# A change to a kernel

A Trainium2 kernel in raw Bass. Each change is traced through the code before it is run; then its result is given, and at the end why.

## The inputs

From the reference program:

~~~python
D_MODEL = 1024
BATCH = 1
SEQ = 1024
DEPTH = 2
GRID_W = 64
CTX_LEN = 256
N_MIXERS = 4
NORM_EPS = 1e-6
FNET_GROUPS = 4
ATTN_HEAD_DIM = 64
ATTN_Q_HEADS = D_MODEL // ATTN_HEAD_DIM
ATTN_KV_HEADS = 2
ATTN_GROUP = ATTN_Q_HEADS // ATTN_KV_HEADS
WINDOW = 128
ATTN_BLOCK = 128
ROPE_THETA = 10000.0
ROPE_PAIRS = ATTN_HEAD_DIM // 4
CONV_WIDTH = 31
GMLP_CHUNK = 128
GMLP_GROUPS = 4
GMLP_HALF = D_MODEL
D_FF = 4 * D_MODEL
kernel_name = 'hybrid_fourier_swa_conv_gmlp_prefix_dit'
_drawn_inputs = setup_inputs
def setup_inputs(seed: int = 0) -> dict:
    key = jax.random.key(seed)
    ks = iter(jax.random.split(key, 40))
    def nrm(shape, s):
        return jax.random.normal(next(ks), shape, jnp.float32) * s
    n_a, n_b, n_c, n_d = (len(range(m, DEPTH, N_MIXERS)) for m in range(N_MIXERS))
    D = D_MODEL
    qkv_w = (ATTN_Q_HEADS + 2 * ATTN_KV_HEADS) * ATTN_HEAD_DIM
    gd = GMLP_HALF // GMLP_GROUPS
    return {
        'x': nrm((BATCH, SEQ, D), 1.0),
        'c': nrm((BATCH, D), 1.0),
        'ctx': nrm((BATCH, CTX_LEN, D), 1.0),
        'c_ctx': nrm((D,), 1.0),
        'ada_w': nrm((DEPTH, D, 6 * D), 0.5 * D ** -0.5),
        'ada_b': nrm((DEPTH, 6 * D), 0.02),
        'norm1_g': 1.0 + nrm((DEPTH, D), 0.05),
        'norm2_g': 1.0 + nrm((DEPTH, D), 0.05),
        'mlp_w1': nrm((DEPTH, D, D_FF), D ** -0.5),
        'mlp_w2': nrm((DEPTH, D_FF, D), D_FF ** -0.5),
        'fnet_w': nrm((n_a, D, D), D ** -0.5),
        'fnet_b': nrm((n_a, D), 0.02),
        'attn_w_qkv': nrm((n_b, D, qkv_w), D ** -0.5),
        'attn_q_g': 1.0 + nrm((n_b, ATTN_HEAD_DIM), 0.05),
        'attn_k_g': 1.0 + nrm((n_b, ATTN_HEAD_DIM), 0.05),
        'attn_sink': nrm((n_b, ATTN_Q_HEADS), 0.5),
        'attn_w_o': nrm((n_b, D, D), D ** -0.5),
        'conv_w_in': nrm((n_c, D, 2 * D), D ** -0.5),
        'conv_b_in': nrm((n_c, 2 * D), 0.02),
        'conv_dw': nrm((n_c, CONV_WIDTH, D), CONV_WIDTH ** -0.5),
        'conv_dw_b': nrm((n_c, D), 0.02),
        'conv_ln_g': 1.0 + nrm((n_c, D), 0.05),
        'conv_ln_b': nrm((n_c, D), 0.02),
        'conv_w_out': nrm((n_c, D, D), D ** -0.5),
        'conv_b_out': nrm((n_c, D), 0.02),
        'gmlp_w_in': nrm((n_d, D, 2 * GMLP_HALF), D ** -0.5),
        'gmlp_b_in': nrm((n_d, 2 * GMLP_HALF), 0.02),
        'gmlp_ln_g': 1.0 + nrm((n_d, GMLP_HALF), 0.05),
        'gmlp_ln_b': nrm((n_d, GMLP_HALF), 0.02),
        'gmlp_w_s': nrm((n_d, GMLP_GROUPS, GMLP_CHUNK, GMLP_CHUNK), 0.5 * GMLP_CHUNK ** -0.5),
        'gmlp_b_s': 1.0 + nrm((n_d, GMLP_GROUPS, GMLP_CHUNK), 0.1),
        'gmlp_w_out': nrm((n_d, GMLP_HALF, D), GMLP_HALF ** -0.5),
    }
def setup_inputs(seed=0):
    import zlib
    import numpy as np
    out = dict(_drawn_inputs(seed))
    spreads = {}
    factors = {'ctx': 3.854,
     'norm1_g': 4.644,
     'fnet_b': 8.0,
     'attn_q_g': 8.0,
     'attn_k_g': 8.0,
     'attn_sink': 8.0}
    for name, (base, spread) in spreads.items():
        noise = np.random.default_rng([zlib.crc32(name.encode()), seed]).standard_normal(out[name].shape)
        drawn = base * np.exp(spread * noise) if base else spread * noise
        out[name] = __import__('jax').numpy.asarray(drawn.astype(out[name].dtype))
    for name, factor in factors.items():
        out[name] = (out[name] * factor).astype(out[name].dtype)
    return out
~~~

## The kernel

This version passes the check below. Parts that the changes do not touch are left out, as marked.

~~~python
import numpy as np
import concourse.bass as bass
from concourse import mybir
from contextlib import ExitStack
F32 = mybir.dt.float32
F32R = mybir.dt.float32r
ALU = mybir.AluOpType
ACT = mybir.ActivationFunctionType
AX = mybir.AxisListType
P = 128
D = 1024
KC = D // P
LAT, CTX = 1024, 256
T = LAT + CTX
NT = T // P
DEPTH = 2
DFF = 4 * D
EPS = 1e-6
HD = 64
HEADS, KVH = 16, 2
QB = LAT // P
KEYS = 3 * P + CTX
GW = 256
BIG = 1e30
PRE = 64
BLOCKS = [(0, 512), (512, 512), (1024, 256)]
V_N1, V_N2, V_ADAB, V_FB, V_C = 0, 16, 32, 128, 136
V_ALL = 152
PIECE = 512
SH1, SC1, G1, SH2, SC2, G2 = range(6)
def f32(ap):
    return ap.bitcast(F32)
def mm3(pe, out, lhs, rhs, first, last):
    (lh, ll), (rh, rl) = lhs, rhs
    pe.matmul(out, lh, rh, start=first, stop=False)
    pe.matmul(out, lh, rl, start=False, stop=False)
# ... lines 37 to 43 stand in the diff
        numbers = []
        def sem(name):
            s = held.enter_context(nc.semaphore(name))
            numbers.append(s.num)
            return s
        def recycle_semaphores():
            with nc.Block() as block:
                @block.gpsimd
                def _(pool):
                    pool.sem_clear(range(min(numbers), max(numbers) + 1))
            held.close()
            numbers.clear()
        def sb(name, shape, dt=F32, where=ctx):
            return where.enter_context(nc.sbuf_tensor(name, shape, dt))
        def banks(name, n, where):
            return [where.enter_context(nc.psum_tensor(f"{name}{i}", [P, 512], F32)) for i in range(n)]
        vec = sb("vec", [P, V_ALL])
        mod = sb("mod", [P, DEPTH, 6, KC, 2])
        g1b = sb("g1b", [P, KC, 2])
        svec = sb("svec", [P, KC, 2])
# ... lines 64 to 108 stand in the diff
                            act.wait_ge(s_ssq, t)
                        act.activation(xsq[:], xt[t % 2][:], ACT.Square, accum_out=ssq[:, t:t + 1]).then_inc(s_ssq, 1)
                        if t + 2 < NT:
# ... lines 112 to 118 stand in the diff
                def _(dve):
                    dve.wait_ge(s_e, 1)
                    dve.tensor_scalar_add(sig[:], sig[:], 1.0).then_inc(s_d, 1)
                    dve.wait_ge(s_d, 1)
                    dve.reciprocal(sig[:], sig[:]).then_inc(s_d, 1)
# ... lines 124 to 167 stand in the diff
        with ExitStack() as att:
            kh = sb("kh", [P, KVH, (QB + 4) * P], F32R, where=att)
            kl = sb("kl", [P, KVH, (QB + 4) * P], F32R, where=att)
            vs = sb("vs", [P, QB + 4, KVH, 2 * HD], F32R, where=att)
            qkv(nc, sem, sb, banks, wqkv, qkg, rope, ident, eps, nh, nl, qd, kh, kl, vs)
            attention(nc, sem, sb, banks, masks, sink, ident, qd, kh, kl, vs, nh, nl)
        ht = sb("ht1", [P, KC, LAT])
        attn_out(nc, sem, sb, banks, wo, park, mod, nh, nl, ht)
        mlp(nc, sem, sb, banks, 1, 2, w1, w2, mod, meanw, eps, nh, nl, ht)
        write_out(nc, sem, sb, banks, ident, ht, out)
def fnet_mix(nc, sem, sb, banks, x, ctxt, dft, rstd_tm, mod, nh, nl):
    GR = D // GW
    SETS = [([(0, 0)], 0, 0, 0), ([(1, 2)], 0, 256, 0), ([(2, 4), (3, 6)], 1, 0, 0), ([(0, 8)], 1, 256, 1)]
    FIXED = {0: 0, 3: 1}
    with ExitStack() as ph:
# ... lines 183 to 197 left out
        seq_ps, y_ps = banks("seq_ps", 4, ph), banks("y_ps", 3, ph)
# ... lines 199 to 204 left out
        cv = ctxt.rearrange("(n p) d -> p n d", p=P)
        with nc.Block() as block:
            @block.gpsimd
            def _(pool):
                for s in (s_xr, s_gl, s_seq, s_uvf, s_uvl, s_y, s_yt, s_yl):
                    pool.sem_inc(s, PRE)
            @block.sync
            def _(sp):
                for i in range(4):
                    if i:
                        sp.wait_ge(s_tl, i)
                    sp.dma_start(tabf[:], dft[i]).then_inc(s_tab, 16)
                with sp.Fori(0, GR) as g:
                    for i in range(2):
                        sp.wait_ge(s_xr, g * 2 + (PRE + i - 1))
                        col = bass.ds(g * GW + i * P, P)
                        sp.dma_start(xg[i][:, 0:QB, :], xv[:, :, col]).then_inc(s_x[i], 16)
                        sp.dma_start(xg[i][:, QB:NT, :], cv[:, :, col]).then_inc(s_x[i], 16)
            @block.scalar
            def _(act):
# ... lines 225 to 227 left out
                for v, n in ((0, LAT), (1, CTX)):
                    act.activation(sdc[:, :, v], mod[:, 0, SH1, :, v], ACT.Copy, scale=float(n)).then_inc(s_c, 1)
                with act.Fori(0, GR) as g:
                    act.wait_ge(s_gain, g + 1)
                    for i in range(2):
# ... lines 233 to 237 left out
                        for j, (_, b, off, v) in enumerate(SETS):
# ... lines 239 to 241 left out
                            act.activation(uvf[u % 2][:].rearrange("p a s -> p (a s)"), seq_ps[j][:], ACT.Copy,
                                           scale=gain[:, i, v:v + 1]).then_inc(s_uvf, 1)
# ... lines 244 to 248 left out
                    for m in range(2):
# ... lines 250 to 252 left out
                        act.activation(dst[:, 0::2, :], y_ps[0][:].rearrange("p (a s) -> p a s", a=2), ACT.Copy,
                                       scale=2.0 ** -9).then_inc(s_yh, 1)
# ... lines 255 to 259 left out
                        act.activation(dst[:, 3, :], yt[:, 256:512], ACT.Copy, scale=2.0 ** -9).then_inc(s_yh, 1)
                        act.wait_ge(s_y, g * 6 + (PRE + 3 * m + 3))
                        act.activation(chunk[:, LAT:T], y_ps[2][:, 0:256], ACT.Copy, scale=2.0 ** -8).then_inc(s_yh, 1)
            @block.vector
            def _(dve):
# ... lines 265 to 268 left out
                with dve.Fori(0, GR) as g:
                    dve.wait_ge(s_uvf, g * 8 + PRE)
                    dve.tensor_copy(gain[:], mod[:, 0, SC1, bass.ds(g * 2, 2), :]).then_inc(s_gain, 1)
                    for i in range(2):
                        dve.wait_ge(s_x[i], g * 32 + 32)
                        dve.wait_ge(s_gl, g * 2 + (PRE + i))
                        dve.tensor_tensor(xr[:].rearrange("p (n c) -> p n c", n=NT), xg[i][:],
                                          rstd_tm[:].rearrange("p (n c) -> p n c", c=1).to_broadcast([P, NT, P]),
                                          ALU.mult).then_inc(s_xr, 1)
                        dve.wait_ge(s_xr, g * 2 + (PRE + i + 1))
                        dve.tensor_tensor(sd[:], xr[:, 0:512], xr[:, 512:1024], ALU.add)
                        dve.tensor_tensor(xr[:, 512:1024], xr[:, 0:512], xr[:, 512:1024], ALU.subtract).then_inc(s_bf, 1)
                        dve.wait_ge(s_bf, g * 2 + (i + 1))
                        dve.tensor_tensor(xr[:, 0:256], sd[:, 0:256], sd[:, 256:512], ALU.add)
# ... lines 283 to 286 left out
                        for j, (_, b, off, v) in enumerate(SETS):
                            u = i * 4 + j
                            dve.wait_ge(s_uvf, g * 8 + (PRE + u + 1))
                            if j in FIXED:
                                c0 = uvf[u % 2][:, 0, 0:1]
                                dve.tensor_tensor(c0, c0, sdc[:, bass.ds(g * 2 + i, 1), v], ALU.add).then_inc(s_fix, 1)
# ... lines 293 to 295 left out
                    for m in range(2):
                        lo = nl[:, bass.ds(g * 2 + m, 1), :].rearrange("p a s -> p (a s)")
                        hi = f32(nh[:, bass.ds(g * 2 + m, 1), :]).rearrange("p a s -> p (a s)")
                        dlo, dhi = (a[:, 0:LAT].rearrange("p (s f) -> p f s", f=4) for a in (lo, hi))
                        dve.wait_ge(s_yh, g * 6 + (3 * m + 1))
                        dve.scalar_tensor_tensor(out=dlo[:, 0::2, :], in0=y_ps[0][:].rearrange("p (a s) -> p a s", a=2),
                                                 scalar=2.0 ** -9, in1=dhi[:, 0::2, :],
                                                 op0=ALU.mult, op1=ALU.subtract).then_inc(s_yl, 1)
                        dve.wait_ge(s_bt, g * 2 + (m + 1))
                        dve.wait_ge(s_yl, g * 6 + (PRE + 3 * m - 1))
                        dve.tensor_tensor(yt[:, 0:256], y_ps[1][:, 0:256], bt[:], ALU.add)
                        dve.tensor_tensor(yt[:, 256:512][:, ::-1], y_ps[1][:, 0:256], bt[:], ALU.subtract).then_inc(s_yt, 1)
                        dve.wait_ge(s_yh, g * 6 + (3 * m + 2))
                        dve.scalar_tensor_tensor(out=dlo[:, 1, :], in0=yt[:, 0:256], scalar=2.0 ** -9, in1=dhi[:, 1, :],
                                                 op0=ALU.mult, op1=ALU.subtract)
                        dve.scalar_tensor_tensor(out=dlo[:, 3, :], in0=yt[:, 256:512], scalar=2.0 ** -9,
                                                 in1=dhi[:, 3, :], op0=ALU.mult, op1=ALU.subtract).then_inc(s_yl, 1)
                        dve.wait_ge(s_yh, g * 6 + (3 * m + 3))
                        dve.scalar_tensor_tensor(out=lo[:, LAT:T], in0=y_ps[2][:, 0:256], scalar=2.0 ** -8,
                                                 in1=hi[:, LAT:T], op0=ALU.mult, op1=ALU.subtract).then_inc(s_yl, 1)
            @block.tensor
            def _(pe):
                pe.wait_ge(s_tl, 4)
                with pe.Fori(0, GR) as g:
                    for i in range(2):
                        pe.wait_ge(s_gl, g * 2 + (PRE + i + 1))
                        for j, (prods, b, off, v) in enumerate(SETS):
                            pe.wait_ge(s_uvf, g * 8 + (PRE + 4 * i + j - 3))
                            terms = [(tab, tile, kt) for tab, tile in prods for kt in range(2)]
                            for n, (tab, tile, kt) in enumerate(terms):
                                last = mm3(pe, seq_ps[j][:], (gh[i][:, tile + kt, :], gl[i][:, tile + kt, :]),
                                           (tabh[:, tab, kt, :], tabl[:, tab, kt, :]), n == 0, n == len(terms) - 1)
                            last.then_inc(s_seq, 1)
                    pe.wait_ge(s_uvl, g * 8 + (PRE + 8))
                    TERMS = [(cs, kt) for cs in range(2) for kt in range(2)]
                    for m in range(2):
# ... lines 332 to 335 left out
                            return uvh[:, b, kt, cs, lo:hi], uvl[:, b, kt, cs, lo:hi]
                        pe.wait_ge(s_yl, g * 6 + (PRE + 3 * m - 2))
                        for n, (cs, kt) in enumerate(TERMS):
                            last = mm3(pe, y_ps[0][:], tab(cs, kt), uv(0, kt, cs, 0, 512), n == 0, n == 3)
                        last.then_inc(s_y, 1)
                        pe.wait_ge(s_yt, g * 2 + (PRE + m))
                        for cs, kt in TERMS:
                            last = mm3(pe, y_ps[1][:, 256 * cs:256 * cs + 256], tab(cs, kt), uv(1, kt, cs, 0, 256),
                                       kt == 0, kt == 1)
                        last.then_inc(s_y, 1)
                        pe.wait_ge(s_yl, g * 6 + (PRE + 3 * m))
# ... lines 347 to 353 stand in the diff
        wh = [sb(f"fwh{i}", [P, KC, P], F32R, where=ph) for i in range(2)]
# ... lines 355 to 361 stand in the diff
        s_wh, s_wl, s_tr, s_eva, s_evd, s_o, s_yb, s_add = (sem(n) for n in (
            "o_wh", "o_wl", "o_tr", "o_ev_act", "o_ev_dve", "o_prod", "o_yb", "o_add"))
# ... lines 364 to 371 stand in the diff
                    if t >= 2:
                        sp.wait_ge(s_tr, 2 * (t - 1))
                    src = x[t * P:(t + 1) * P, :] if t < QB else ctxt[(t - QB) * P:(t - QB + 1) * P, :]
                    sp.dma_start(xt[t % 2][:], src).then_inc(s_x[t % 2], 16)
                with sp.Fori(0, KC // 2) as r:
                    for i in range(2):
                        sp.wait_ge(s_wl, r * 2 + (PRE + i - 1))
                        sp.dma_start(wf[i][:], fnet_w[bass.ds(r * 2 + i, 1)].rearrange("a p k n -> p (a k) n")).then_inc(s_w[i], 16)
            @block.scalar
            def _(act):
                for t in range(NT):
                    act.wait_ge(s_tr, 2 * t + 1)
                    act.activation(ht[:, 0:4, t * P:(t + 1) * P], tr_ps[2 * (t % 2)][:].rearrange("p (k c) -> p k c", k=4),
                                   ACT.Copy).then_inc(s_eva, 1)
                with act.Fori(0, KC // 2) as r:
                    act.wait_ge(s_gate, r + 1)
                    for i in range(2):
                        act.wait_ge(s_w[i], r * 16 + 16)
                        act.wait_ge(s_o, r * 6 + (PRE + 3 * i - 3))
                        act.activation(wh[i][:], wf[i][:], ACT.Copy).then_inc(s_wh, 1)
                        for b, (t0, n) in enumerate(BLOCKS):
                            act.wait_ge(s_o, r * 6 + (PRE + 3 * i + b + 1))
                            act.wait_ge(s_add, r * 6 + (PRE + 3 * i + b - 2))
                            v = int(t0 >= LAT)
                            act.activation(yb[b][:, 0:n], o_ps[b][:, 0:n], ACT.Identity, scale=gate[:, i, v:v + 1],
                                           bias=bias[:, i, v:v + 1]).then_inc(s_yb, 1)
            @block.vector
            def _(dve):
                for t in range(NT):
                    dve.wait_ge(s_tr, 2 * t + 2)
                    dve.tensor_copy(ht[:, 4:8, t * P:(t + 1) * P],
# ... lines 403 to 408 stand in the diff
                    dve.tensor_copy(bias[:], g1b[:, bass.ds(r * 2, 2), :]).then_inc(s_gate, 1)
                    for i in range(2):
                        dve.wait_ge(s_wh, r * 2 + (i + 1))
                        lo_part(dve, wl[i][:], wf[i][:], wh[i][:]).then_inc(s_wl, 1)
                        for b, (t0, n) in enumerate(BLOCKS):
# ... lines 414 to 419 stand in the diff
                    pe.wait_ge(s_x[t % 2], 16 * (t // 2 + 1))
                    if t >= 2:
                        pe.wait_ge(s_eva, t - 1)
                        pe.wait_ge(s_evd, t - 1)
                    for half in range(2):
                        for k in range(4):
                            kk = 4 * half + k
                            last = pe.transpose(tr_ps[2 * (t % 2) + half][:, k * P:(k + 1) * P],
                                                xt[t % 2][:, kk * P:(kk + 1) * P], ident[:])
                        last.then_inc(s_tr, 1)
                with pe.Fori(0, KC // 2) as r:
                    for i in range(2):
                        pe.wait_ge(s_wl, r * 2 + (PRE + i + 1))
                        for b, (t0, n) in enumerate(BLOCKS):
                            pe.wait_ge(s_yb, r * 6 + (PRE + 3 * i + b - 2))
                            for k in range(KC):
# ... lines 436 to 441 stand in the diff
    NB = nblocks
    N = f"l{layer}_"
    U1, U2 = 2 * NB, KC * NB
    with ExitStack() as ph:
        ah = sb(N + "ah", [P, 2, T], F32R, where=ph)
        al = sb(N + "al", [P, 2, T], F32R, where=ph)
        w1f, w2f = sb(N + "w1f", [P, KC, 2 * P], where=ph), sb(N + "w2f", [P, 2, D], where=ph)
        w1h, w2h = sb(N + "w1h", [P, KC, 2 * P], F32R, where=ph), sb(N + "w2h", [P, 2, D], F32R, where=ph)
        w1l, w2l = sb(N + "w1l", [P, KC, 2 * P], F32R, where=ph), sb(N + "w2l", [P, 2, D], F32R, where=ph)
        rel = [sb(f"{N}rel{i}", [P, 512], where=ph) for i in range(2)]
        sq = [sb(f"{N}sq{i}", [P, 512], where=ph) for i in range(2)]
        rb = sb(N + "rb", [P, 512], where=ph)
        z_ps, y_ps = banks(N + "z_ps", 2, ph), banks(N + "yy_ps", 4, ph)
        ms_ps = banks(N + "ms_ps", 2, ph)
        s_w1, s_w2 = sem(N + "w1"), sem(N + "w2")
        s_sq, s_ms, s_std, s_rb, s_t, s_n, s_nh, s_nl = (sem(N + n) for n in ("nsq", "nms", "nstd", "nrb", "nt", "nn", "nnh", "nnl"))
        s_w1h, s_w1l, s_w2h, s_w2l = (sem(N + n) for n in ("w1h", "w1l", "w2h", "w2l"))
        s_z, s_rel, s_ah, s_al, s_sqr, s_y, s_acc = (sem(N + n) for n in ("z", "rel", "ah", "al", "sqr", "y", "acc"))
        with nc.Block() as block:
            @block.sync
            def _(sp):
                with sp.Fori(0, PAIRS) as p:
                    sp.wait_ge(s_w1l, p + PRE)
                    sp.dma_start(w1f[:], w1[layer, bass.ds(p, 1)].rearrange("a p k n -> p (a k) n")).then_inc(s_w1, 16)
                    sp.wait_ge(s_w2l, p + PRE)
                    sp.dma_start(w2f[:], w2[layer, bass.ds(p * 2, 2)].rearrange("c p n -> p c n")).then_inc(s_w2, 16)
            @block.gpsimd
            def _(pool):
                for s in (s_w1l, s_w2l, s_z, s_rel, s_al, s_y, s_acc):
                    pool.sem_inc(s, PRE)
                with pool.Fori(0, PAIRS) as p:
# ... lines 473 to 477 left out
            def _(act):
                u = 0
                for b, (t0, n) in enumerate(TB):
                    for k in range(KC):
                        if b * KC + k >= 2:
                            act.wait_ge(s_ms, b * KC + k - 1)
                        act.activation(rel[k % 2][:, 0:n], ht[:, k, t0:t0 + n], ACT.Square).then_inc(s_sq, 1)
# ... lines 485 to 487 left out
                    act.activation(rb[:, 0:n], ms_ps[b % 2][:, 0:n], ACT.Sqrt, bias=eps[:]).then_inc(s_std, 1)
                    for k in range(KC):
                        v = int(t0 >= LAT)
                        act.wait_ge(s_t, u + 1)
                        act.activation(sq[k % 2][:, 0:n], sq[k % 2][:, 0:n], ACT.Identity, scale=mod[:, layer, SC2, k, v:v + 1],
                                       bias=mod[:, layer, SH2, k, v:v + 1]).then_inc(s_n, 1)
                        act.wait_ge(s_n, u + 1)
                        act.activation(nh[:, k, t0:t0 + n], sq[k % 2][:, 0:n], ACT.Copy).then_inc(s_nh, 1)
                        u += 1
                act.wait_ge(s_nl, u)
                with act.Fori(0, PAIRS) as p:
# ... lines 499 to 513 left out
            def _(dve):
                u = 0
                for b, (t0, n) in enumerate(TB):
                    dve.wait_ge(s_std, b + 1)
                    dve.reciprocal(rb[:, 0:n], rb[:, 0:n]).then_inc(s_rb, 1)
                    dve.wait_ge(s_rb, b + 1)
                    for k in range(KC):
                        if u >= 2:
                            dve.wait_ge(s_nl, u - 1)
                        dve.tensor_tensor(sq[k % 2][:, 0:n], ht[:, k, t0:t0 + n], rb[:, 0:n], ALU.mult).then_inc(s_t, 1)
                        if u >= 1:
# ... lines 525 to 527 left out
                            lo_part(dve, nl[:, pk, p0:p0 + pn], sq[pk % 2][:, 0:pn], nh[:, pk, p0:p0 + pn]).then_inc(s_nl, 1)
# ... lines 529 to 531 left out
                lo_part(dve, nl[:, KC - 1, p0:p0 + pn], sq[(KC - 1) % 2][:, 0:pn], nh[:, KC - 1, p0:p0 + pn]).then_inc(s_nl, 1)
                with dve.Fori(0, PAIRS) as p:
                    for c in range(2):
                        for b, (t0, n) in enumerate(TB):
                            u = c * NB + b
                            dve.wait_ge(s_rel, p * U1 + (PRE + u + 1))
                            dve.tensor_tensor(sq[u % 2][:, 0:n], rel[u % 2][:, 0:n], rel[u % 2][:, 0:n], ALU.mult).then_inc(s_sqr, 1)
# ... lines 539 to 542 left out
                    for b, (t0, n) in enumerate(TB):
                        for m in range(KC):
# ... lines 545 to 548 left out
                            dve.scalar_tensor_tensor(out=h, in0=y_ps[u % 4][:, 0:n], scalar=mod[:, layer, G2, m, v:v + 1], in1=h,
                                                     op0=ALU.mult, op1=ALU.add).then_inc(s_acc, 1)
            @block.tensor
            def _(pe):
                for b, (t0, n) in enumerate(TB):
                    if b >= 2:
                        pe.wait_ge(s_std, b - 1)
# ... lines 556 to 559 left out
                with pe.Fori(0, PAIRS) as p:
                    pe.wait_ge(s_w1l, p + (PRE + 1))
                    for c in range(2):
                        for b, (t0, n) in enumerate(TB):
                            u = c * NB + b
                            pe.wait_ge(s_rel, p * U1 + (PRE + u - 1))
                            for k in range(KC):
                                cols = slice(c * P, (c + 1) * P)
                                last = mm3(pe, z_ps[u % 2][:, 0:n], (w1h[:, k, cols], w1l[:, k, cols]),
                                           (nh[:, k, t0:t0 + n], nl[:, k, t0:t0 + n]), k == 0, k == KC - 1)
                            last.then_inc(s_z, 1)
                    pe.wait_ge(s_w2l, p + (PRE + 1))
                    for b, (t0, n) in enumerate(TB):
                        pe.wait_ge(s_al, p * U1 + (PRE + NB + b + 1))
                        for m in range(KC):
                            u = b * KC + m
                            pe.wait_ge(s_acc, p * U2 + (PRE + u - 3))
                            for c in range(2):
                                last = mm3(pe, y_ps[u % 4][:, 0:n], (w2h[:, c, m * P:(m + 1) * P], w2l[:, c, m * P:(m + 1) * P]),
                                           (ah[:, c, t0:t0 + n], al[:, c, t0:t0 + n]), c == 0, c == 1)
                            last.then_inc(s_y, 1)
def norm_out(nc, sem, sb, banks, layer, park, mod, meanw, eps, nh, nl, ht):
    with ExitStack() as ph:
# ... lines 583 to 586 left out
        s_park, s_sq, s_ms, s_std, s_rb, s_t, s_n, s_nh, s_nl = (sem("q_" + n) for n in (
            "park", "sq", "ms", "std", "rb", "t", "n", "nh", "nl"))
        UN = [(b, t0, n, k) for b, (t0, n) in enumerate(BLOCKS) for k in range(KC)]
        with nc.Block() as block:
# ... lines 591 to 595 left out
            def _(act):
# ... lines 597 to 607 left out
                for u, (b, t0, n, k) in enumerate(UN):
# ... lines 609 to 612 left out
                    act.activation(tn[u % 2][:, 0:n], tn[u % 2][:, 0:n], ACT.Identity, scale=mod[:, layer, SC1, k, v:v + 1],
                                   bias=mod[:, layer, SH1, k, v:v + 1]).then_inc(s_n, 1)
# ... lines 615 to 638 left out
def qkv(nc, sem, sb, banks, wqkv, qkg, rope, ident, eps, nh, nl, qd, kh, kl, vs):
    KV0 = D
    COLS = [(KV0, 2 * KVH * HD), (0, 512), (512, 512)]
    UNITS = [(0, t) for t in range(NT)] + [(c, t) for c in (1, 2) for t in range(QB)]
    HB = 8
    first = {c: min(u for u, (cc, _) in enumerate(UNITS) if cc == c) for c in range(3)}
    with ExitStack() as ph:
# ... lines 646 to 657 left out
        s_rope, s_g, s_tabs, s_w, s_wh, s_wl = (sem("k_" + n) for n in ("rope", "g", "tabs", "w", "wh", "wl"))
        s_p, s_raw, s_sq, s_ss, s_std, s_dv, s_done, s_vh, s_vl = (sem("k_" + n) for n in (
# ... lines 660 to 665 left out
        with nc.Block() as block:
# ... lines 667 to 791 left out
            def _(pe):
                for u, (c, t) in enumerate(UNITS):
# ... lines 794 to 798 left out
                    for k in range(KC):
                        cols = slice(t * P, (t + 1) * P)
                        last = mm3(pe, p_ps[u % 3][:, 0:w], (nh[:, k, cols], nl[:, k, cols]), (wh[:, k, 0:w], wl[:, k, 0:w]),
# ... lines 802 to 810 left out
def attention(nc, sem, sb, banks, masks, sink, ident, qd, kh, kl, vs, nh, nl):
# ... lines 812 to 815 left out
    with ExitStack() as ph:
# ... lines 817 to 832 left out
        s_qtr, s_qh, s_qs, s_sc, s_s, s_col, s_e, s_rd, s_p = (sem("t_" + n) for n in (
            "qtr", "qh", "qs", "scores", "masked", "sinkcol", "exp", "rden", "prob"))
        s_pt, s_ph, s_pl, s_o, s_ot, s_of, s_oh, s_ol = (sem("t_" + n) for n in ("ptr", "pth", "ptl", "pv", "ot", "of", "oh", "ol"))
# ... lines 836 to 852 left out
        with nc.Block() as block:
# ... lines 854 to 956 left out
            def _(pe):
                def step_q(jj, n):
# ... lines 959 to 961 left out
                    for h in range(4):
                        last = pe.transpose(q_ps[:, h * P:(h + 1) * P], qb[:, i, h].rearrange("p a d -> p (a d)"), ident[:])
# ... lines 964 to 976 left out
                def step_b(jj, n):
# ... lines 978 to 986 left out
                    for kb in range(KB):
                        slot = (n + kb) % 2
                        pe.wait_ge(s_pl, at(jj, n, KB, kb - 1))
                        for h in range(4):
                            last = pe.transpose(t_ps[slot][:, h * P:(h + 1) * P], sc[:, i, h, kb * P:(kb + 1) * P], ident[:])
# ... lines 992 to 998 left out
def attn_out(nc, sem, sb, banks, wo, park, mod, nh, nl, ht):
    TB = BLOCKS[:2]
    with ExitStack() as ph:
# ... lines 1002 to 1005 left out
        s_h, s_wh, s_wl, s_o, s_add = (sem("w_" + n) for n in ("ht", "wh", "wl", "prod", "add"))
        s_w = [sem(f"w_w{i}") for i in range(2)]
        with nc.Block() as block:
            @block.gpsimd
            def _(pool):
                for s in (s_wl, s_o, s_add):
                    pool.sem_inc(s, PRE)
            @block.sync
            def _(sp):
                with sp.Fori(0, KC // 2) as r:
                    for i in range(2):
                        sp.wait_ge(s_wl, r * 2 + (PRE + i - 1))
                        sp.dma_start(wf[i][:], wo[bass.ds(r * 2 + i, 1)].rearrange("a p k n -> p (a k) n")).then_inc(s_w[i], 16)
            @block.scalar
            def _(act):
                act.dma_start(ht[:], park).then_inc(s_h, 16)
                with act.Fori(0, KC // 2) as r:
                    for i in range(2):
                        act.wait_ge(s_w[i], r * 16 + 16)
                        act.wait_ge(s_o, r * 4 + (PRE + 2 * i - 2))
                        act.activation(wh[i][:], wf[i][:], ACT.Copy).then_inc(s_wh, 1)
            @block.vector
            def _(dve):
                dve.wait_ge(s_h, 16)
                with dve.Fori(0, KC // 2) as r:
                    for i in range(2):
                        dve.wait_ge(s_wh, r * 2 + (i + 1))
                        lo_part(dve, wl[i][:], wf[i][:], wh[i][:]).then_inc(s_wl, 1)
                        for b, (t0, n) in enumerate(TB):
                            h = ht[:, bass.ds(r * 2 + i, 1), t0:t0 + n].rearrange("p a s -> p (a s)")
                            dve.wait_ge(s_o, r * 4 + (PRE + 2 * i + b + 1))
                            dve.scalar_tensor_tensor(out=h, in0=o_ps[2 * i + b][:, 0:n], scalar=mod[:, 1, G1, bass.ds(r * 2 + i, 1), 0],
                                                     in1=h, op0=ALU.mult, op1=ALU.add).then_inc(s_add, 1)
            @block.tensor
            def _(pe):
                with pe.Fori(0, KC // 2) as r:
                    for i in range(2):
                        pe.wait_ge(s_wl, r * 2 + (PRE + i + 1))
                        for b, (t0, n) in enumerate(TB):
                            pe.wait_ge(s_add, r * 4 + (PRE + 2 * i + b - 3))
                            for k in range(KC):
                                last = mm3(pe, o_ps[2 * i + b][:, 0:n], (wh[i][:, k, :], wl[i][:, k, :]),
                                           (nh[:, k, t0:t0 + n], nl[:, k, t0:t0 + n]), k == 0, k == KC - 1)
                            last.then_inc(s_o, 1)
def write_out(nc, sem, sb, banks, ident, ht, out):
    with ExitStack() as ph:
        ob = [sb(f"ob{i}", [P, D], where=ph) for i in range(2)]
        ps = banks("w_ps", 4, ph)
        s_tr, s_a, s_d = sem("z_tr"), sem("z_act"), sem("z_dve")
        s_out = [sem(f"z_out{i}") for i in range(2)]
        with nc.Block() as block:
            @block.sync
            def _(sp):
                for t in range(QB):
                    sp.wait_ge(s_a, t + 1)
                    sp.wait_ge(s_d, t + 1)
# ... lines 1062 to 1065 left out
            def _(act):
                for t in range(QB):
# ... lines 1068 to 1070 left out
                    act.activation(ob[t % 2][:, 0:512], ps[2 * (t % 2)][:], ACT.Copy).then_inc(s_a, 1)
            @block.vector
            def _(dve):
                for t in range(QB):
# ... lines 1075 to 1077 left out
                    dve.tensor_copy(ob[t % 2][:, 512:1024], ps[2 * (t % 2) + 1][:]).then_inc(s_d, 1)
            @block.tensor
            def _(pe):
                for t in range(QB):
                    if t >= 2:
                        pe.wait_ge(s_a, t - 1)
                        pe.wait_ge(s_d, t - 1)
                    for half in range(2):
                        for k in range(4):
                            last = pe.transpose(ps[2 * (t % 2) + half][:, k * P:(k + 1) * P],
                                                ht[:, 4 * half + k, t * P:(t + 1) * P], ident[:])
                        last.then_inc(s_tr, 1)
def dft_tables():
    t, s = np.arange(256)[:, None], np.arange(256)[None, :]
    out = []
    for s1 in (0, 2, 1):
        a = 2 * np.pi * (((4 * s + s1) * t) % LAT) / LAT
        out.append(np.concatenate([np.cos(a), np.sin(a)], axis=1))
    c, s_ = out[2][:, :256], out[2][:, 256:]
    out.append(np.concatenate([-s_, c], axis=1))
    return np.stack([o.reshape(2, P, 512).transpose(1, 0, 2) for o in out]).astype(np.float32)
def rope_tables():
    inv = 10000.0 ** (-np.arange(16, dtype=np.float32) / np.float32(16))
    pos = np.arange(LAT)
    ar = (pos // 64).astype(np.float32)[:, None] * inv[None, :]
    ac = (pos % 64).astype(np.float32)[:, None] * inv[None, :]
    cos = np.concatenate([np.cos(ar), np.cos(ar), np.cos(ac), np.cos(ac)], axis=1)
    sin = np.concatenate([-np.sin(ar), np.sin(ar), -np.sin(ac), np.sin(ac)], axis=1)
    cos = np.concatenate([cos, np.ones((CTX, HD))]).reshape(NT, P, HD)
    sin = np.concatenate([sin, np.zeros((CTX, HD))]).reshape(NT, P, HD)
    return np.stack([cos, sin]).transpose(2, 0, 1, 3).astype(np.float32)
def band_masks():
    q, k = np.arange(P)[:, None], np.arange(P)[None, :]
    m = np.stack([np.where(k >= q, 0, BIG), np.where(k <= q, 0, BIG)])
    m = np.repeat(m[None], QB, axis=0)
    m[0, 0] = BIG
    m[QB - 1, 1] = BIG
    return m.transpose(2, 0, 1, 3).astype(np.float32)
def kernel(**inputs):
    import concourse.bacc as bacc
    from concourse.bass_utils import run_bass_kernel_spmd
    a = {k: np.ascontiguousarray(v) for k, v in inputs.items()}
    def columns(v):
        return v.reshape(-1, P).T
    cc = np.stack([columns(a["c"]), columns(a["c_ctx"])], axis=2).reshape(P, 2 * KC)
# ... lines 1123 to 1131 stand in the diff
        "wo": a["attn_w_o"][0].reshape(KC, P, KC, P).transpose(2, 1, 0, 3),
        "qkg": np.broadcast_to(np.concatenate([a["attn_q_g"][0], a["attn_k_g"][0]]), (P, 2 * HD)),
        "sink": np.broadcast_to(a["attn_sink"][0], (P, HEADS)),
        "dft": dft_tables(), "rope": rope_tables(), "masks": band_masks(), "eye": np.eye(P, dtype=np.float32),
    }
    arrays = {k: np.ascontiguousarray(v) for k, v in arrays.items()}
    nc = bacc.Bacc("TRN2", target_bir_lowering=False, num_devices=1)
    args = [nc.dram_tensor(n, v.shape, mybir.dt.from_np(v.dtype), kind="ExternalInput").ap() for n, v in arrays.items()]
    out = nc.dram_tensor("out", (LAT, D), F32, kind="ExternalOutput").ap()
    park = nc.dram_tensor("park", (P, KC, LAT), F32, kind="Internal").ap()
    qd = nc.dram_tensor("queries", (QB, HEADS // 4, P, 4 * HD), F32, kind="Internal").ap()
    hybrid_kernel(nc, *args, out, park, qd)
    r = run_bass_kernel_spmd(nc, [arrays], core_ids=[0])
    return r.results[0]["out"].reshape(1, LAT, D)
~~~

## The check

Each version is built for the chip and then run in the instruction-level simulator with its race detector on. The run must end, and the outputs must be finite and agree with the reference within bounds. A version can fail by a data race, a semaphore race, a deadlock, NaN or inf, wrong values, a read of memory that it has not written, or a refusal by the build. The simulator fills memory that was never written with NaN and refuses most reads of bytes that still belong to an earlier tile.

## Change 1, to the kernel above

~~~diff
--- before.py
+++ after.py
@@ -37,7 +37,7 @@
     return pe.matmul(out, ll, rh, start=False, stop=last)
 def lo_part(eng, lo, full, hi):
     return eng.tensor_tensor(lo, full, f32(hi), ALU.subtract)
-def hybrid_kernel(nc, x, ctxt, vecs, ada_w, w1, w2, fnet_w, wqkv, wo, qkg, sink, dft, rope, masks, eye, out, park, qd):
+def hybrid_kernel(nc, x, ctxt, vecs, ada0, ada1, w1, w2, fnet_w, wqkv, wo, qkg, sink, dft, rope, masks, eye, out, park, qd):
     ctx = ExitStack()
     with ctx:
         held = ExitStack()
@@ -64,45 +64,48 @@
         ident = sb("ident", [P, P])
         meanw = sb("meanw", [P, P])
         eps = sb("eps", [P, 1])
+        ones = sb("ones", [P, 1])
         rstd_tm = sb("rstd_tm", [P, NT])
         def shift(l, n, k, v):
             return mod[:, l, (SH1, SH2)[n], k, v:v + 1]
         def scale(l, n, k, v):
             return mod[:, l, (SC1, SC2)[n], k, v:v + 1]
         RING = 4
-        PIECES = DEPTH * 6 * D // PIECE
+        PIECES = 6 * D // PIECE
+        M = PIECE // P
         with ExitStack() as ph:
             wbuf = [sb(f"ada_w{i}", [P, KC, PIECE], where=ph) for i in range(RING)]
+            rows = [sb(f"ada_row{i}", [2, PIECE], where=ph) for i in range(2)]
             xt = [sb(f"xt{i}", [P, D], where=ph) for i in range(2)]
             xsq = sb("xsq", [P, D], where=ph)
             sig = sb("sig", [P, KC, 2], where=ph)
             ssq = sb("ssq", [P, NT], where=ph)
-            ps = banks("ada_ps", 1, ph)[0]
+            row_ps, col_ps = banks("ada_ps", 2, ph), banks("adac_ps", 1, ph)[0]
             s_small, s_eps, s_e, s_d, s_silu = sem("a_small"), sem("a_eps"), sem("a_exp"), sem("a_d"), sem("a_silu")
             s_w = [sem(f"a_w{i}") for i in range(RING)]
             s_x = [sem(f"a_x{i}") for i in range(2)]
-            s_ada, s_ssq, s_std = sem("a_done"), sem("a_ssq"), sem("a_std")
+            s_row, s_ev, s_col, s_ssq, s_std = sem("a_row"), sem("a_ev"), sem("a_col"), sem("a_ssq"), sem("a_std")
             with nc.Block() as block:
                 @block.sync
                 def _(sp):
                     sp.dma_start(vec[:], vecs).then_inc(s_small, 16)
-                    sp.dma_start(ident[:], eye).then_inc(s_small, 16)
-                    with sp.Fori(0, PIECES // RING) as r:
-                        for i in range(RING):
-                            sp.wait_ge(s_ada, r * RING + (PRE + i + 1 - RING))
-                            sp.dma_start(wbuf[i][:], ada_w[bass.ds(r * RING + i, 1)]
-                                         .rearrange("a p k n -> p (a k) n")).then_inc(s_w[i], 16)
+                    for i in range(PIECES):
+                        if i >= RING:
+                            sp.wait_ge(s_row, i + 1 - RING)
+                        sp.dma_start(wbuf[i % RING][:], ada0[i]).then_inc(s_w[i % RING], 16)
+                        if i == 0:
+                            sp.dma_start(ident[:], eye).then_inc(s_small, 16)
                 @block.gpsimd
                 def _(pool):
-                    pool.sem_inc(s_ada, PRE)
                     pool.memset(eps[:], EPS).then_inc(s_eps, 1)
                     pool.memset(meanw[:], 1.0 / D).then_inc(s_eps, 1)
+                    pool.memset(ones[:], 1.0).then_inc(s_eps, 1)
                 @block.scalar
                 def _(act):
+                    act.wait_ge(s_small, 16)
+                    act.activation(sig[:], vec[:, V_C:V_C + 2 * KC], ACT.Exp, scale=-1.0).then_inc(s_e, 1)
                     act.dma_start(xt[0][:], x[0:P, :]).then_inc(s_x[0], 16)
                     act.dma_start(xt[1][:], x[P:2 * P, :]).then_inc(s_x[1], 16)
-                    act.wait_ge(s_small, 32)
-                    act.activation(sig[:], vec[:, V_C:V_C + 2 * KC], ACT.Exp, scale=-1.0).then_inc(s_e, 1)
                     for t in range(NT):
                         act.wait_ge(s_x[t % 2], 16 * (t // 2 + 1))
                         if t:
@@ -112,7 +115,7 @@
                             act.wait_ge(s_ssq, t + 1)
                             src = x[(t + 2) * P:(t + 3) * P, :] if t + 2 < QB else ctxt[(t + 2 - QB) * P:(t + 3 - QB) * P, :]
                             act.dma_start(xt[t % 2][:], src).then_inc(s_x[t % 2], 16)
-                    act.wait_ge(s_eps, 2)
+                    act.wait_ge(s_eps, 3)
                     act.wait_ge(s_ssq, NT)
                     act.activation(ssq[:], ssq[:], ACT.Sqrt, bias=eps[:], scale=1.0 / D).then_inc(s_std, 1)
                 @block.vector
@@ -124,44 +127,54 @@
                     dve.wait_ge(s_d, 2)
                     dve.tensor_tensor(svec[:], sig[:], vec[:, V_C:V_C + 2 * KC].rearrange("p (k v) -> p k v", v=2),
                                       ALU.mult).then_inc(s_silu, 1)
+                    for i in range(PIECES):
+                        dve.wait_ge(s_row, i + 1)
+                        if i >= 2:
+                            dve.wait_ge(s_col, i - 1)
+                        dve.tensor_copy(rows[i % 2][:], row_ps[i % 2][0:2, :]).then_inc(s_ev, 1)
                     dve.wait_ge(s_std, 1)
                     dve.reciprocal(rstd_tm[:], ssq[:]).then_inc(s_d, 1)
-                    dve.wait_ge(s_ada, PRE + PIECES)
-                    modv = mod[:].rearrange("p l s k v -> p (l s k) v")
-                    bias = vec[:, V_ADAB:V_ADAB + DEPTH * 6 * KC].rearrange("p (m v) -> p m v", v=1)
-                    dve.tensor_tensor(modv, ps[:, 0:2 * DEPTH * 6 * KC].rearrange("p (m v) -> p m v", v=2),
-                                      bias.to_broadcast([P, DEPTH * 6 * KC, 2]), ALU.add).then_inc(s_d, 1)
-                    n = 4
-                    for l in range(DEPTH):
-                        for which, col in ((SC1, V_N1), (SC2, V_N2)):
-                            for v in range(2):
-                                dve.wait_ge(s_d, n)
-                                m = mod[:, l, which, :, v]
-                                dve.scalar_tensor_tensor(out=m, in0=m, scalar=1.0, in1=vec[:, col + KC * l:col + KC * (l + 1)],
-                                                         op0=ALU.add, op1=ALU.mult).then_inc(s_d, 1)
-                                n += 1
+                    dve.wait_ge(s_col, PIECES)
+                    bias = vec[:, V_ADAB:V_ADAB + 6 * KC].rearrange("p (m v) -> p m v", v=1)
+                    dve.tensor_tensor(mod[:, 0].rearrange("p s k v -> p (s k) v"),
+                                      col_ps[:, 0:12 * KC].rearrange("p (m v) -> p m v", v=2),
+                                      bias.to_broadcast([P, 6 * KC, 2]), ALU.add).then_inc(s_d, 1)
+                    dve.wait_ge(s_d, 4)
+                    for which, col in ((SC1, V_N1), (SC2, V_N2)):
+                        for v in range(2):
+                            m = mod[:, 0, which, :, v]
+                            dve.scalar_tensor_tensor(out=m, in0=m, scalar=1.0, in1=vec[:, col:col + KC],
+                                                     op0=ALU.add, op1=ALU.mult).then_inc(s_d, 1)
                     for v in range(2):
                         dve.tensor_tensor(g1b[:, :, v], mod[:, 0, G1, :, v], vec[:, V_FB:V_FB + KC], ALU.mult).then_inc(s_d, 1)
                 @block.tensor
                 def _(pe):
                     pe.wait_ge(s_silu, 1)
-                    M = PIECE // P
-                    with pe.Fori(0, PIECES // RING) as r:
-                        for i in range(RING):
-                            pe.wait_ge(s_w[i], r * 16 + 16)
-                            for m in range(M):
-                                for k in range(KC):
-                                    last = pe.matmul(ps[:, bass.ds(r * (RING * M * 2) + (i * M + m) * 2, 2)],
-                                                     wbuf[i][:, k, m * P:(m + 1) * P], svec[:, k, :],
-                                                     start=(k == 0), stop=(k == KC - 1))
-                                    if m == M - 1 and k == KC - 1:
-                                        last.then_inc(s_ada, 1)
+                    def columns(i):
+                        pe.wait_ge(s_ev, i + 1)
+                        for m in range(M):
+                            c = 2 * (i * M + m)
+                            last = pe.transpose(col_ps[:, c:c + 2], rows[i % 2][:, m * P:(m + 1) * P], ident[0:2, 0:2])
+                        last.then_inc(s_col, 1)
+                    for i in range(PIECES):
+                        pe.wait_ge(s_w[i % RING], 16 * (i // RING + 1))
+                        if i >= 2:
+                            pe.wait_ge(s_ev, i - 1)
+                        for k in range(KC):
+                            last = pe.matmul(row_ps[i % 2][0:2, :], svec[:, k, :], wbuf[i % RING][:, k, :],
+                                             start=(k == 0), stop=(k == KC - 1))
+                        last.then_inc(s_row, 1)
+                        if i == 0:
+                            pe.wait_ge(s_small, 32)
+                        else:
+                            columns(i - 1)
+                    columns(PIECES - 1)
         nh = sb("nh", [P, KC, T], F32R)
         nl = sb("nl", [P, KC, T], F32R)
         fnet_mix(nc, sem, sb, banks, x, ctxt, dft, rstd_tm, mod, nh, nl)
         with ExitStack() as layer0:
             ht = sb("ht0", [P, KC, T], where=layer0)
-            fnet_out(nc, sem, sb, banks, x, ctxt, fnet_w, mod, g1b, ident, nh, nl, ht)
+            fnet_out(nc, sem, sb, banks, x, ctxt, fnet_w, ada1, vec, svec, ones, mod, g1b, ident, nh, nl, ht)
             mlp(nc, sem, sb, banks, 0, 3, w1, w2, mod, meanw, eps, nh, nl, ht)
             norm_out(nc, sem, sb, banks, 1, park, mod, meanw, eps, nh, nl, ht)
         recycle_semaphores()
@@ -347,7 +360,12 @@
                         for n, (cs, kt) in enumerate(TERMS):
                             last = mm3(pe, y_ps[2][:, 0:256], tab(cs, kt), uv(1, kt, cs, 256, 512), n == 0, n == 3)
                         last.then_inc(s_y, 1)
-def fnet_out(nc, sem, sb, banks, x, ctxt, fnet_w, mod, g1b, ident, nh, nl, ht):
+def fnet_out(nc, sem, sb, banks, x, ctxt, fnet_w, ada1, vec, svec, ones, mod, g1b, ident, nh, nl, ht):
+    UNITS, SLOTS, UW = 6, 3, 4 * PIECE
+    M = PIECE // P
+    STEPS = [(u, kk, c) for u in range(UNITS) for kk in range(4 if u < 2 else 2) for c in range(2)]
+    NS = len(STEPS)
+    STEPS_TO = [sum(1 for s in STEPS if s[0] <= u) for u in range(UNITS)]
     with ExitStack() as ph:
         xt = [sb(f"fx{i}", [P, D], where=ph) for i in range(2)]
         wf = [sb(f"fw{i}", [P, KC, P], where=ph) for i in range(2)]
@@ -355,7 +373,12 @@
         wl = [sb(f"fwl{i}", [P, KC, P], F32R, where=ph) for i in range(2)]
         yb = [sb(f"fy{i}", [P, 512], where=ph) for i in range(3)]
         gate, bias = sb("gate", [P, 2, 2], where=ph), sb("gbias", [P, 2, 2], where=ph)
+        aw = [sb(f"aw{i}", [P, UW], where=ph) for i in range(SLOTS)]
+        acc = sb("ada_acc", [P, 2, 2, PIECE], where=ph)
         tr_ps, o_ps = banks("tr_ps", 4, ph), banks("o_ps", 3, ph)
+        ada_ps = banks("ada1_ps", 1, ph)[0]
+        s_aw = [sem(f"o_aw{i}") for i in range(SLOTS)]
+        s_st, s_red, s_m = sem("o_ada_step"), sem("o_ada_reduced"), sem("o_ada_mod")
         s_gate = sem("o_gate")
         s_x = [sem(f"o_x{i}") for i in range(2)]
         s_w = [sem(f"o_w{i}") for i in range(2)]
@@ -364,8 +387,12 @@
         with nc.Block() as block:
             @block.gpsimd
             def _(pool):
-                for s in (s_wl, s_o, s_yb, s_add):
+                for s in (s_wl, s_o, s_yb, s_add, s_st, s_red):
                     pool.sem_inc(s, PRE)
+                with pool.Fori(0, KC // 2) as r:
+                    for u in range(UNITS):
+                        pool.wait_ge(s_st, r * NS + (PRE + (STEPS_TO[u - SLOTS] if u >= SLOTS else STEPS_TO[u + SLOTS] - NS)))
+                        pool.dma_start(aw[u % SLOTS][:], ada1[bass.ds(r, 1), u].rearrange("a p n -> p (a n)")).then_inc(s_aw[u % SLOTS], 16)
             @block.sync
             def _(sp):
                 for t in range(NT):
@@ -403,6 +430,23 @@
                                     tr_ps[2 * (t % 2) + 1][:].rearrange("p (k c) -> p k c", k=4)).then_inc(s_evd, 1)
                 dve.wait_ge(s_evd, NT)
                 dve.wait_ge(s_eva, NT)
+                def ada_steps(r, i0, i1):
+                    for i in range(i0, i1):
+                        u, kk, c = STEPS[i]
+                        grp = int(u >= 2)
+                        k = 4 * u + kk if u < 2 else 2 * (u - 2) + kk
+                        w = aw[u % SLOTS][:, kk * PIECE:(kk + 1) * PIECE] if grp == 0 else \
+                            aw[u % SLOTS][:, (2 * kk + c) * PIECE:(2 * kk + c + 1) * PIECE]
+                        s = svec[:, k, 0:1] if grp else svec[:, k, c:c + 1]
+                        if kk == 0 and c == 0:
+                            dve.wait_ge(s_aw[u % SLOTS], r * 32 + 16 * (u // SLOTS + 1))
+                        if k == 0:
+                            dve.wait_ge(s_red, r * 2 + (PRE + grp - 1))
+                            dve.tensor_scalar_mul(acc[:, grp, c], w, s).then_inc(s_st, 1)
+                        else:
+                            dve.wait_ge(s_st, r * NS + (PRE + i - 1))
+                            dve.scalar_tensor_tensor(out=acc[:, grp, c], in0=w, scalar=s, in1=acc[:, grp, c],
+                                                     op0=ALU.mult, op1=ALU.add).then_inc(s_st, 1)
                 with dve.Fori(0, KC // 2) as r:
                     dve.wait_ge(s_yb, r * 6 + PRE)
                     dve.tensor_copy(gate[:], mod[:, 0, G1, bass.ds(r * 2, 2), :])
@@ -414,6 +458,21 @@
                             dve.wait_ge(s_yb, r * 6 + (PRE + 3 * i + b + 1))
                             h = ht[:, bass.ds(r * 2 + i, 1), t0:t0 + n].rearrange("p a s -> p (a s)")
                             dve.tensor_tensor(h, h, yb[b][:, 0:n], ALU.add).then_inc(s_add, 1)
+                            if b < 2:
+                                ada_steps(r, (2 * i + b) * NS // 4, (2 * i + b + 1) * NS // 4)
+                dve.wait_ge(s_red, PRE + 2 * (KC // 2))
+                ada_b = vec[:, V_ADAB + 6 * KC:V_ADAB + 12 * KC]
+                both = 2 * KC
+                dve.tensor_tensor(mod[:, 1, 0:2].rearrange("p s k v -> p (s k) v"),
+                                  ada_ps[:, 0:2 * both].rearrange("p (m v) -> p m v", v=2),
+                                  ada_b[:, 0:both].rearrange("p (m v) -> p m v", v=1).to_broadcast([P, both, 2]), ALU.add).then_inc(s_m, 1)
+                dve.tensor_tensor(mod[:, 1, 2:6, :, 0].rearrange("p s k -> p (s k)"), ada_ps[:, 2 * both:2 * both + 4 * KC],
+                                  ada_b[:, both:], ALU.add).then_inc(s_m, 1)
+                dve.wait_ge(s_m, 2)
+                for which, col, v in ((SC1, V_N1, 0), (SC1, V_N1, 1), (SC2, V_N2, 0)):
+                    m = mod[:, 1, which, :, v]
+                    dve.scalar_tensor_tensor(out=m, in0=m, scalar=1.0, in1=vec[:, col + KC:col + 2 * KC],
+                                             op0=ALU.add, op1=ALU.mult).then_inc(s_m, 1)
             @block.tensor
             def _(pe):
                 for t in range(NT):
@@ -436,6 +495,15 @@
                                 last = mm3(pe, o_ps[b][:, 0:n], (wh[i][:, k, :], wl[i][:, k, :]),
                                            (nh[:, k, t0:t0 + n], nl[:, k, t0:t0 + n]), k == 0, k == KC - 1)
                             last.then_inc(s_o, 1)
+                        pe.wait_ge(s_st, r * NS + (PRE + (i + 1) * NS // 2))
+                        for m in range(M):
+                            for c in range(2):
+                                if i == 0:
+                                    col = ada_ps[:, bass.ds(r * (2 * M) + (2 * m + c), 1)]
+                                else:
+                                    col = ada_ps[:, bass.ds(r * (2 * M) + (4 * KC + c * M + m), 1)]
+                                last = pe.matmul(col, acc[:, i, c, m * P:(m + 1) * P], ones[:], start=True, stop=True)
+                        last.then_inc(s_red, 1)
 def mlp(nc, sem, sb, banks, layer, nblocks, w1, w2, mod, meanw, eps, nh, nl, ht):
     PAIRS = DFF // (2 * P)
     TB = BLOCKS[:nblocks]
@@ -1123,9 +1191,13 @@
     vecs = np.concatenate([columns(a["norm1_g"]), columns(a["norm2_g"]), columns(a["ada_b"]), columns(a["fnet_b"]), cc], axis=1)
     negated = (np.arange(D) // GW) * GW + (-np.arange(D)) % GW
     fnet_w = a["fnet_w"][0][negated].reshape(KC, P, KC, P).transpose(2, 1, 0, 3)
+    pieces = a["ada_w"].reshape(DEPTH, KC, P, 6 * D // PIECE, PIECE).transpose(0, 3, 2, 1, 4)
+    both = pieces[1, 0:4].reshape(4, P, 2, 4 * PIECE).transpose(0, 2, 1, 3)
+    lat = pieces[1, 4:12].reshape(4, 2, P, 4, 2, PIECE).transpose(0, 3, 2, 4, 1, 5).reshape(4, 4, P, 4 * PIECE)
+    units = np.concatenate([both, lat], axis=1)
     arrays = {
         "x": a["x"][0], "ctx": a["ctx"][0], "vecs": vecs,
-        "ada_w": a["ada_w"].reshape(DEPTH, KC, P, 6 * D // PIECE, PIECE).transpose(0, 3, 2, 1, 4).reshape(-1, P, KC, PIECE),
+        "ada0": pieces[0], "ada1": units,
         "w1": a["mlp_w1"].reshape(DEPTH, KC, P, DFF // (2 * P), 2 * P).transpose(0, 3, 2, 1, 4),
         "w2": a["mlp_w2"].reshape(DEPTH, DFF // P, P, D),
         "fnet_w": fnet_w, "wqkv": a["attn_w_qkv"][0],
~~~

### Trace

1. Hunks in order.
   - Signature: `ada_w` becomes `ada0, ada1`.
   - Phase 1: adds `ones`, `rows`, `row_ps` (2 banks), `col_ps` (1 bank) and `s_row`, `s_ev`, `s_col`; removes `s_ada`. `PIECES` becomes 12.
   - SP: `ident` load moves behind `ada0[0]`.
   - Pool: a third memset.
   - ACT: waits `s_small` 16, then Exp, then the x loads; later `s_eps` 3.
   - DVE: evacuates rows, finishes layer 0 of `mod`.
   - PE: row matmuls and transposes.
   - `fnet_out`: adds `aw`, `acc`, `ada_ps`, `s_aw`, `s_st`, `s_red`, `s_m`; Pool streams units, DVE accumulates, PE reduces, DVE writes `mod[:, 1]`.
   - Host: `pieces`, `both`, `lat`, `units`.

2. Row ring.
   - SP at i=4 waits `s_row` 1, so piece 0 has left `wbuf[0]`; at i=11 it waits 8, piece 7, slot 3.
   - PE waits `16 * (i // RING + 1)`: 16 at i=0, 32 at i=4, 48 at i=11. One load per slot is in flight.
   - `row_ps[i % 2]`: PE at i=2 waits `s_ev` 1; DVE overwrites `rows[0]` at i=2 after `s_col` 1.
   - PE runs matmuls 0 and 1, then `columns(0)` with `s_ev` 1; the last `columns(11)` needs 12. No cycle appears.

3. Operands. The stationary operand `svec[:, k, :]` is [128,2], the moving one is 512 fp32 wide, and the output is `[0:2, 512]`, one bank. The transpose of [2,128] with `ident[0:2, 0:2]` gives [128,2] at c=2(4i+m), last c=94. DVE reads 96 columns of `col_ps` after `s_col` 12. These are legal and complete.

4. Who guarantees `vec` at ACT's Exp? SP issues `sp.dma_start(vec[:], vecs).then_inc(s_small, 16)`. It then issues `ada0[0]` on another semaphore, then `sp.dma_start(ident[:], eye).then_inc(s_small, 16)`. Between the first and third nothing waits: i=0 skips `if i >= RING`. ACT waits `act.wait_ge(s_small, 16)`. The old wait was 32, the total of both loads.
   - Each DMA is split over up to 16 engines, each posting its own +1. "DMA: Bandwidth & Descriptors" in the Trainium skill says that two DMAs in flight on one semaphore can let the earlier threshold pass by mixing their increments. It also says completion is not FIFO per issuing engine.
   - With 15 increments from `vec` and one from `ident`, 16 is met while one engine's share of `vec` is missing.
   - The 16 is therefore a wait that different increments can meet. `ada0[0]` lying between the two is distance in the queue, not a wait. No second wait on ACT covers `vec` before Exp.

5. Does PE's use of `s_small` repair it? `pe.wait_ge(s_small, 32)` comes before the first transpose, so `ident` is safe. It comes after `s_silu`, which already depends on Exp. DVE's reads of `vec` for `svec` hang only on `s_e`, so they inherit the weak wait.

6. `s_d` counts: add 1, reciprocal 2, rstd 3, bias add 4. `dve.wait_ge(s_d, 4)` precedes the scale updates, which touch disjoint columns, and `g1b` reads G1. `s_eps` reaches 3 by Pool alone.

7. `STEPS`: units 0 and 1 give 8 each, units 2 to 5 give 4 each; NS=32, STEPS_TO=[8,16,20,24,28,32].
   - Pool at r=0 waits 56, 60, 64 for slots 0, 1, 2, then 72, 80, 84. At r=1, u=0 waits 88 = PRE+24, the end of unit 3, the previous user of slot 0. At r=3, u=5 waits 96+64+20, the end of unit 2.
   - `s_aw` waits are 16 and 32 at r=0, 48 and 64 at r=1; each refill waits for the previous contents to be consumed, which itself waited for that load. No overlap as in step 4 occurs here.

8. `acc`: step i≥2 waits `PRE + i - 1`, so steps 0 to i-2 are complete, including the same c at i-2. Group 0 is steps 0 to 15, group 1 is 16 to 31; chunks of NS//4=8 are placed after b=0 and b=1. PE waits PRE+16 then PRE+32. At r=1 DVE's first writes wait `s_red` PRE+1 (group 0 of r=0) and PRE+2 (group 1). PE reaches them without DVE's current trip, so no deadlock.

9. Layout. `both` gives (r, u, p, 4 k-chunks × 512), k=4u+kk. `lat` gives (r, u, p, kk, c, 512), so piece 4+2r+c at column block 2kk+c matches. The `ada_ps` columns r·8+2m+c fill 0 to 31; r·8+32+4c+m fills 32 to 63. A `start=True` matmul clears bits, not data, so earlier columns survive. DVE reads after `PRE + 8`.

10. Entries `mod[:, 1, 2:6, :, 1]` are never written. Layer 1's printed readers beyond SH1 and SC1 are `mlp` over two latent blocks (v=0) and `attn_out` with index 0. No reader of column 1 is printed.

11. Space in `fnet_out`: 81920 for nh and nl, 40960 ht, 8192 xt, 24576 weights, 6144 yb, 24576 aw, 8192 acc and about 3 KiB of small tiles come to some 193 KiB of 208. PSUM holds 4+3+1=8 banks. `ones` is memset in an earlier block than its PE reads.

12. Weighing. The layer 1 stream and the row path count out correctly. The first fault met is the wait of 16 on `s_small` with two unordered loads posting to it. It is an ambiguous wait on any schedule, even if the data usually lands in time. The resulting access to `vec` could be reported as a data race, but the cause is the semaphore. The forecast is a semaphore race; doubt remains over how strictly two loads on one queue are treated.

Verdict before the run: it fails with a semaphore race (chance of passing: 20 in 100).

### Result

The version failed with a semaphore race.

~~~text
SemaphoreRace: Activation (I-82) waits for semaphore $100 a_small >= 16, which can be met by SP (I-52) (incremented it to 16) and also by SP (I-54) (incremented it to 32): on hardware the wait may pass after either.
~~~

## Trying a fix

Step 4 found this fault. In the message I-82 is ACT's `act.wait_ge(s_small, 16)`; SP's I-52 and I-54 are the `vec` and `ident` loads, reaching 16 and 32 on `a_small`. `ident` needs its own semaphore, which keeps ACT's early Exp.

~~~diff
--- before.py
+++ after.py
@@ -86,4 +86,5 @@
             s_x = [sem(f"a_x{i}") for i in range(2)]
             s_row, s_ev, s_col, s_ssq, s_std = sem("a_row"), sem("a_ev"), sem("a_col"), sem("a_ssq"), sem("a_std")
+            s_ident = sem("a_ident")
             with nc.Block() as block:
                 @block.sync
@@ -95,5 +96,5 @@
                         sp.dma_start(wbuf[i % RING][:], ada0[i]).then_inc(s_w[i % RING], 16)
                         if i == 0:
-                            sp.dma_start(ident[:], eye).then_inc(s_small, 16)
+                            sp.dma_start(ident[:], eye).then_inc(s_ident, 16)
                 @block.gpsimd
                 def _(pool):
@@ -166,5 +167,5 @@
                         last.then_inc(s_row, 1)
                         if i == 0:
-                            pe.wait_ge(s_small, 32)
+                            pe.wait_ge(s_ident, 16)
                         else:
                             columns(i - 1)
~~~

Only the `vec` load now posts to `s_small`, so 16 means all of `vec` has landed; PE's first transpose waits for 16 on `s_ident`, posted by the `ident` load alone. PE's use of `svec` still depends on `vec` through `s_silu`. The patch costs one semaphore and no memory. The remaining risk is a later fault that the first one hid, in the row transposes or the layer 1 stream, whose counts close when recounted. Chance of passing: 86 in 100.

The patched version passed the check.

The pass confirms that the shared semaphore was the only fault the check met; the patched version was not run on a chip. The patch cures the fault and gives up nothing: `vec`, `ada0[0]` and `ident` are still queued without a wait between them, and Exp still waits for `vec` alone. Moving `vec` to its own semaphore would mend the same fault if ACT's wait were changed to it and PE's wait on `s_small` lowered from 32 to 16, since a wait left at 32 would never be met (not run).

## Why change 1 failed

A wait on a semaphore is sound when the increments it does not count come after the wait, or after the ones it counts. Before the change ACT waited for 32, the total of both loads, so no increment was left uncounted; after it the increments of the `ident` load were ordered after neither.

By the Trainium skill's page "DMA: Bandwidth & Descriptors" a chip is exposed too, since nothing orders DMAs across engines: Exp could read an unlanded share of `vec`. The 2 MiB `ada0[0]` load queued between them does not order them (not run on a chip).

The trace in hindsight. The forecast was right and for the real cause. Step 4 decided it, with the comparison of 16 with the old total of 32. Step 5 correctly found that PE's wait for 32 does not repair Exp's read.

Step 12's doubt about two loads on one queue is settled for this wait: the checker does not take queue order as order between their increments of `s_small`. Step 8 is false in one detail: not every step i≥2 waits for `PRE + i - 1` on `s_st`. Steps 16 and 17 have k=0, so they take the branch `if k == 0:` and wait on `s_red` instead; that is enough, since from r=1 on it shows PE's reduction of group 1 of `acc` in the previous trip done, which itself waited on `s_st` for DVE's writes there. Step 10 rests partly on left-out readers, though the pass fits it.

To carry over. When a wait is lowered from the total of several DMAs on one semaphore to the share of the first, check that each later DMA is issued only after that wait has been met or after the increments it counts have all arrived, or has its own semaphore; a large load queued between them is not an order.
